# Software-pipelined prompt attention heads, and background tasks issued at ordinary scheduling priority

A Trainium2 kernel in Tile, reviewed for correctness before it was run.

## The reference

~~~python
import functools
import numpy as np
import jax
import jax.numpy as jnp
from jax import lax
D_MODEL = 2048
BATCH = 1
SEQ = 256
DEPTH = 1
DEC_BATCH = 8
DEC_SEQ = 4
PAST_LEN = 1024
PAGE_SIZE = 128
D_CONV = 1024
CONV_W = 3
N_HEADS = 16
N_KV_HEADS = 4
HEAD_DIM = 128
GROUP = N_HEADS // N_KV_HEADS
ROT_DIM = HEAD_DIM // 4
N_IDX_HEADS = 16
IDX_DIM = 64
IDX_ROT_DIM = IDX_DIM // 4
TOPK_MAX = 256
ROPE_THETA = 500000.0
D_FF = 5632
Q_BLOCK = 128
LN_EPS = 1e-5
DEEPNORM_ALPHA = (2.0 * DEPTH) ** 0.25
DEEPNORM_BETA = (8.0 * DEPTH) ** -0.25
D_Q = N_HEADS * HEAD_DIM
D_KV = N_KV_HEADS * HEAD_DIM
D_IQ = N_IDX_HEADS * IDX_DIM
SPLIT_SIZES = (D_CONV, D_CONV, D_CONV, D_Q, D_KV, D_KV, D_IQ, IDX_DIM, N_IDX_HEADS, D_MODEL, D_MODEL)
D_IN = sum(SPLIT_SIZES)
kernel_name = 'dsa_shortconv_parallel_hybrid_step'
def _layer_norm(x, g, b):
    xf = x.astype(jnp.float32)
    mu = jnp.mean(xf, axis=-1, keepdims=True)
    var = jnp.mean(jnp.square(xf - mu), axis=-1, keepdims=True)
    y = (xf - mu) * lax.rsqrt(var + LN_EPS) * g.astype(jnp.float32) + b.astype(jnp.float32)
    return y.astype(x.dtype)
def _partial_rope(x, pos, rot_dim):
    half = rot_dim // 2
    inv_freq = ROPE_THETA ** (-jnp.arange(half, dtype=jnp.float32) / half)
    ang = pos.astype(jnp.float32)[:, None] * inv_freq[None, :]
    cos = jnp.cos(ang)[None, :, None, :]
    sin = jnp.sin(ang)[None, :, None, :]
    xr = x[..., :rot_dim].astype(jnp.float32)
    x1, x2 = xr[..., :half], xr[..., half:]
    rot = jnp.concatenate([x1 * cos - x2 * sin, x2 * cos + x1 * sin], axis=-1).astype(x.dtype)
    return jnp.concatenate([rot, x[..., rot_dim:]], axis=-1)
def _causal_dwconv(u, hist, w):
    T = u.shape[1]
    ext = jnp.concatenate([hist, u], axis=1)
    y = ext[:, 0:T] * w[0]
    for j in range(1, CONV_W):
        y = y + ext[:, j:j + T] * w[j]
    return y, ext[:, -(CONV_W - 1):]
def _index_scores(iq, ik, iw):
    s = jnp.einsum('bthd,bsd->bths', iq, ik, preferred_element_type=jnp.float32)
    return jnp.einsum('bths,bth->bts', jax.nn.relu(s * IDX_DIM ** -0.5), iw.astype(jnp.float32))
def _gather_rows(rows, idx):
    return jax.vmap(lambda r, i: r[i])(rows, idx)
def _sparse_attend(q, k_sel, v_sel, valid):
    B, T = q.shape[:2]
    qg = q.reshape(B, T, N_KV_HEADS, GROUP, HEAD_DIM)
    logits = jnp.einsum('btkgd,btskd->btkgs', qg, k_sel, preferred_element_type=jnp.float32) * HEAD_DIM ** -0.5
    logits = jnp.where(valid[:, :, None, None, :], logits, -jnp.inf)
    p = jax.nn.softmax(logits, axis=-1).astype(v_sel.dtype)
    o = jnp.einsum('btkgs,btskd->btkgd', p, v_sel)
    return o.reshape(B, T, D_Q)
def _prompt_attention(q, k, v, iq, ik, iw):
    B, T = q.shape[:2]
    topk = min(TOPK_MAX, T // 4)
    key_pos = jnp.arange(T, dtype=jnp.int32)
    def block(i):
        start = i * Q_BLOCK
        qb = lax.dynamic_slice_in_dim(q, start, Q_BLOCK, axis=1)
        iqb = lax.dynamic_slice_in_dim(iq, start, Q_BLOCK, axis=1)
        iwb = lax.dynamic_slice_in_dim(iw, start, Q_BLOCK, axis=1)
        qpos = start + jnp.arange(Q_BLOCK, dtype=jnp.int32)
        scores = _index_scores(iqb, ik, iwb)
        scores = jnp.where((key_pos[None, :] <= qpos[:, None])[None], scores, -jnp.inf)
        _, idx = lax.top_k(scores, topk)
        valid = idx <= qpos[None, :, None]
        return _sparse_attend(qb, _gather_rows(k, idx), _gather_rows(v, idx), valid)
    out = lax.map(block, jnp.arange(T // Q_BLOCK, dtype=jnp.int32))
    return jnp.swapaxes(out, 0, 1).reshape(B, T, D_Q)
def _sample_attention(q, k, v, iq, ik, iw, cache_k, cache_v, cache_idx_k, page_table, layer):
    B, T = q.shape[:2]
    n_pages = PAST_LEN // PAGE_SIZE
    L = PAST_LEN + T
    topk = min(TOPK_MAX, L // 4)
    ik_past = cache_idx_k[layer, page_table].reshape(B, n_pages * PAGE_SIZE, IDX_DIM)
    ik_all = jnp.concatenate([ik_past, ik], axis=1)
    qpos = PAST_LEN + jnp.arange(T, dtype=jnp.int32)
    scores = _index_scores(iq, ik_all, iw)
    scores = jnp.where((jnp.arange(L, dtype=jnp.int32)[None, :] <= qpos[:, None])[None], scores, -jnp.inf)
    _, idx = lax.top_k(scores, topk)
    valid = idx <= qpos[None, :, None]
    in_past = (idx < PAST_LEN)[..., None, None]
    pidx = jnp.minimum(idx, PAST_LEN - 1)
    phys = jax.vmap(lambda pt, i: pt[i])(page_table, pidx // PAGE_SIZE)
    off = pidx % PAGE_SIZE
    nidx = jnp.clip(idx - PAST_LEN, 0, T - 1)
    k_sel = jnp.where(in_past, cache_k[layer, phys, off], _gather_rows(k, nidx))
    v_sel = jnp.where(in_past, cache_v[layer, phys, off], _gather_rows(v, nidx))
    return _sparse_attend(q, k_sel, v_sel, valid)
def _layer(x, pos, attend, conv_a_hist, ffn_hist, w_in, idx_k_norm_g, idx_k_norm_b, conv_a_w, w_a_out,
           w_attn_out, w_mix_out, ln1_g, ln1_b, w_up, w_gate, conv_ffn_w, conv_ffn_b, w_down, ln2_g, ln2_b):
    B, T, _ = x.shape
    z = jnp.einsum('btd,de->bte', x, w_in)
    points = [int(p) for p in np.cumsum(SPLIT_SIZES)[:-1]]
    cb, cc, ch, q, k, v, iq, ik, iw, ga, gb = jnp.split(z, points, axis=-1)
    y_conv, new_conv_a = _causal_dwconv(cc * ch, conv_a_hist, conv_a_w)
    y_a = jnp.einsum('btc,cd->btd', cb * y_conv, w_a_out)
    q = _partial_rope(q.reshape(B, T, N_HEADS, HEAD_DIM), pos, ROT_DIM)
    k = _partial_rope(k.reshape(B, T, N_KV_HEADS, HEAD_DIM), pos, ROT_DIM)
    v = v.reshape(B, T, N_KV_HEADS, HEAD_DIM)
    iq = _partial_rope(iq.reshape(B, T, N_IDX_HEADS, IDX_DIM), pos, IDX_ROT_DIM)
    ik = _partial_rope(_layer_norm(ik, idx_k_norm_g, idx_k_norm_b)[:, :, None, :], pos, IDX_ROT_DIM)[:, :, 0, :]
    iw = iw * N_IDX_HEADS ** -0.5
    y_b = jnp.einsum('bte,ed->btd', attend(q, k, v, iq, ik, iw), w_attn_out)
    m = jax.nn.sigmoid(ga) * y_a + jax.nn.sigmoid(gb) * y_b
    h = _layer_norm(DEEPNORM_ALPHA * x + jnp.einsum('btd,de->bte', m, w_mix_out), ln1_g, ln1_b)
    u = jnp.einsum('btd,df->btf', h, w_up)
    g = jnp.einsum('btd,df->btf', h, w_gate)
    uc, new_conv_ffn = _causal_dwconv(u, ffn_hist, conv_ffn_w)
    f = jnp.einsum('btf,fd->btd', jax.nn.gelu(uc + conv_ffn_b) * g, w_down)
    out = _layer_norm(DEEPNORM_ALPHA * h + f, ln2_g, ln2_b)
    return out, k, v, ik, new_conv_a, new_conv_ffn
def setup_inputs(seed: int = 0) -> dict:
    key = jax.random.key(seed)
    ks = jax.random.split(key, 26)
    n_pages = PAST_LEN // PAGE_SIZE
    n_phys = (DEC_BATCH * n_pages * 5) // 4
    def nrm(k, shape, scale):
        return jax.random.normal(k, shape, jnp.float32) * scale
    x_prompt = nrm(ks[0], (BATCH, SEQ, D_MODEL), 1.0)
    x_sample = nrm(ks[1], (DEC_BATCH, DEC_SEQ, D_MODEL), 1.0)
    cache_k = nrm(ks[2], (DEPTH, n_phys, PAGE_SIZE, N_KV_HEADS, HEAD_DIM), 1.0)
    cache_v = nrm(ks[3], (DEPTH, n_phys, PAGE_SIZE, N_KV_HEADS, HEAD_DIM), 1.0)
    cache_idx_k = nrm(ks[4], (DEPTH, n_phys, PAGE_SIZE, IDX_DIM), 1.0)
    state_conv_a = nrm(ks[5], (DEPTH, DEC_BATCH, CONV_W - 1, D_CONV), 1.0)
    state_conv_ffn = nrm(ks[6], (DEPTH, DEC_BATCH, CONV_W - 1, D_FF), 1.0)
    page_table = jax.random.permutation(ks[7], n_phys)[:DEC_BATCH * n_pages].reshape(DEC_BATCH, n_pages).astype(jnp.int32)
    col_scale = jnp.concatenate([
        jnp.ones((3 * D_CONV + D_Q + D_KV,), jnp.float32),
        jnp.full((D_KV,), DEEPNORM_BETA, dtype=jnp.float32),
        jnp.ones((D_IQ + IDX_DIM + N_IDX_HEADS + 2 * D_MODEL,), jnp.float32)])
    w_in = nrm(ks[8], (DEPTH, D_MODEL, D_IN), D_MODEL ** -0.5) * col_scale
    idx_k_norm_g = 1.0 + nrm(ks[9], (DEPTH, IDX_DIM), 0.02)
    idx_k_norm_b = nrm(ks[10], (DEPTH, IDX_DIM), 0.02)
    conv_a_w = nrm(ks[11], (DEPTH, CONV_W, D_CONV), CONV_W ** -0.5)
    w_a_out = nrm(ks[12], (DEPTH, D_CONV, D_MODEL), DEEPNORM_BETA * D_CONV ** -0.5)
    w_attn_out = nrm(ks[13], (DEPTH, D_Q, D_MODEL), DEEPNORM_BETA * D_Q ** -0.5)
    w_mix_out = nrm(ks[14], (DEPTH, D_MODEL, D_MODEL), DEEPNORM_BETA * D_MODEL ** -0.5)
    ln1_g = 1.0 + nrm(ks[15], (DEPTH, D_MODEL), 0.02)
    ln1_b = nrm(ks[16], (DEPTH, D_MODEL), 0.02)
    w_up = nrm(ks[17], (DEPTH, D_MODEL, D_FF), D_MODEL ** -0.5)
    w_gate = nrm(ks[18], (DEPTH, D_MODEL, D_FF), D_MODEL ** -0.5)
    conv_ffn_w = nrm(ks[19], (DEPTH, CONV_W, D_FF), CONV_W ** -0.5)
    conv_ffn_b = nrm(ks[20], (DEPTH, D_FF), 0.02)
    w_down = nrm(ks[21], (DEPTH, D_FF, D_MODEL), DEEPNORM_BETA * D_FF ** -0.5)
    ln2_g = 1.0 + nrm(ks[22], (DEPTH, D_MODEL), 0.02)
    ln2_b = nrm(ks[23], (DEPTH, D_MODEL), 0.02)
    return {'x_prompt': x_prompt, 'x_sample': x_sample, 'cache_k': cache_k, 'cache_v': cache_v,
            'cache_idx_k': cache_idx_k, 'state_conv_a': state_conv_a, 'state_conv_ffn': state_conv_ffn,
            'page_table': page_table, 'w_in': w_in, 'idx_k_norm_g': idx_k_norm_g, 'idx_k_norm_b': idx_k_norm_b,
            'conv_a_w': conv_a_w, 'w_a_out': w_a_out, 'w_attn_out': w_attn_out, 'w_mix_out': w_mix_out,
            'ln1_g': ln1_g, 'ln1_b': ln1_b, 'w_up': w_up, 'w_gate': w_gate, 'conv_ffn_w': conv_ffn_w,
            'conv_ffn_b': conv_ffn_b, 'w_down': w_down, 'ln2_g': ln2_g, 'ln2_b': ln2_b}
def reference(x_prompt, x_sample, cache_k, cache_v, cache_idx_k, state_conv_a, state_conv_ffn, page_table,
              w_in, idx_k_norm_g, idx_k_norm_b, conv_a_w, w_a_out, w_attn_out, w_mix_out, ln1_g, ln1_b,
              w_up, w_gate, conv_ffn_w, conv_ffn_b, w_down, ln2_g, ln2_b):
    bp, tp = x_prompt.shape[:2]
    bs, ts = x_sample.shape[:2]
    pos_p = jnp.arange(tp, dtype=jnp.int32)
    pos_s = PAST_LEN + jnp.arange(ts, dtype=jnp.int32)
    hp, hs = x_prompt, x_sample
    kp, vp, ikp, cap, cfp = [], [], [], [], []
    kss, vss, iks, cas, cfs = [], [], [], [], []
    for l in range(DEPTH):
        wts = (w_in[l], idx_k_norm_g[l], idx_k_norm_b[l], conv_a_w[l], w_a_out[l], w_attn_out[l], w_mix_out[l],
               ln1_g[l], ln1_b[l], w_up[l], w_gate[l], conv_ffn_w[l], conv_ffn_b[l], w_down[l], ln2_g[l], ln2_b[l])
        zero_a = jnp.zeros((bp, CONV_W - 1, D_CONV), hp.dtype)
        zero_f = jnp.zeros((bp, CONV_W - 1, D_FF), hp.dtype)
        hp, k1, v1, ik1, ca1, cf1 = _layer(hp, pos_p, _prompt_attention, zero_a, zero_f, *wts)
        kp.append(k1); vp.append(v1); ikp.append(ik1); cap.append(ca1); cfp.append(cf1)
        attend_s = functools.partial(_sample_attention, cache_k=cache_k, cache_v=cache_v,
                                     cache_idx_k=cache_idx_k, page_table=page_table, layer=l)
        hs, k2, v2, ik2, ca2, cf2 = _layer(hs, pos_s, attend_s, state_conv_a[l], state_conv_ffn[l], *wts)
        kss.append(k2); vss.append(v2); iks.append(ik2); cas.append(ca2); cfs.append(cf2)
    return (hp, hs, jnp.stack(kp), jnp.stack(vp), jnp.stack(ikp), jnp.stack(cap), jnp.stack(cfp),
            jnp.stack(kss), jnp.stack(vss), jnp.stack(iks), jnp.stack(cas), jnp.stack(cfs))
_drawn_inputs = setup_inputs
def setup_inputs(seed=0):
    import zlib
    import numpy as np
    out = dict(_drawn_inputs(seed))
    spreads = {}
    factors = {'cache_k': 4.304,
     'cache_v': 3.396,
     'cache_idx_k': 3.866,
     'ln1_b': 2.763,
     'conv_ffn_b': 8.0,
     'ln2_g': 2.829,
     'ln2_b': 2.878}
    for name, (base, spread) in spreads.items():
        noise = np.random.default_rng([zlib.crc32(name.encode()), seed]).standard_normal(out[name].shape)
        drawn = base * np.exp(spread * noise) if base else spread * noise
        out[name] = jnp.asarray(drawn.astype(out[name].dtype))
    for name, factor in factors.items():
        out[name] = (out[name] * factor).astype(out[name].dtype)
    return out
~~~

## The kernel before

This version passed the check below.

Parts that the change does not touch are left out, as marked.

~~~python
import numpy as np
from contextlib import ExitStack
import concourse.bass as bass
import concourse.tile as tile
from concourse import bacc, mybir
from concourse.bass_utils import run_bass_kernel_spmd
from concourse._compat import with_exitstack
F32 = mybir.dt.float32
F32R = mybir.dt.float32r
BF16 = mybir.dt.bfloat16
I32 = mybir.dt.int32
AF = mybir.ActivationFunctionType
ALU = mybir.AluOpType
AX = mybir.AxisListType
P = 128
T = 288
TP = 256
NB = 8
TS = 4
D = 2048
KD = 16
DC = 1024
DFF = 5632
KF = 44
NH = 16
NKV = 4
NPG = 8
NEW = 32
SL = 1024 + NEW
GP = 4
ALPHA = 2.0 ** 0.25
EPS = 1e-5
SCALE = 128.0 ** -0.5
BIG = -(2.0 ** 100)
FILL = -3.0e38
MARK = -3.4e38
CUT = -3.2e38
THETA = 5e5
C_B, C_C, C_H, C_Q, C_K, C_V, C_IQ, C_IK, C_GA, C_GB = (
    0, 1024, 2048, 3072, 5120, 5632, 6144, 7168, 7248, 9296)
CONST_LAYOUT = {}
def build_consts():
    parts = []
    pos = np.concatenate([np.arange(TP), np.tile(1024 + np.arange(TS), NB)]).astype(np.float32)
    def angles(half):
        e = (-np.arange(half, dtype=np.float32) / np.float32(half)).astype(np.float64)
        inv = (THETA ** e).astype(np.float32)
        ang = (pos[:, None] * inv[None, :]).astype(np.float32).astype(np.float64)
        return np.cos(ang).astype(np.float32), np.sin(ang).astype(np.float32)
    def add(name, a):
# ... lines 51 to 54 left out
        parts.append(full)
    add("ident", np.eye(P, dtype=np.float32))
    add("ones", np.ones((P, P), np.float32))
    c, s = angles(16)
# ... lines 59 to 79 left out
    for n in (8, GP):
        part = np.arange(P) * n // P
        add(f"hot{n}", (part[:, None] == np.arange(n)).astype(np.float32))
        add(f"row{n}", (np.arange(P) % (P // n)).astype(np.float32)[:, None])
    add("rowhl", np.array([[1, 0], [0, 1], [1, 0], [1, 0], [0, 1]], np.float32))
    return np.ascontiguousarray(np.concatenate(parts, 1))
CONSTS = build_consts()
IN_NAMES = ["x_prompt", "x_sample", "cache_k", "cache_v", "cache_idx_k", "state_conv_a", "state_conv_ffn",
# ... lines 88 to 90 left out
OUT_SHAPES = [(1, 256, 2048), (8, 4, 2048), (1, 1, 256, 4, 128), (1, 1, 256, 4, 128), (1, 1, 256, 64),
# ... lines 92 to 94 left out
def kernel_body(ctx: ExitStack, tc: tile.TileContext, ins, outs):
    nc = tc.nc
    PSUM = bass.MemoryType.PSUM
    (o_yp, o_ys, o_kp, o_vp, o_ikp, o_cap, o_cfp, o_ks, o_vs, o_iks, o_cas, o_cfs) = outs
    def pool(name, stack=None, bufs=1, **kw):
        return (stack or ctx).enter_context(tc.tile_pool(name=name, bufs=bufs, reuse_waits="tile", **kw))
# ... lines 101 to 104 left out
    PS = {}
    def psum_pools(a, b):
        st_ = ExitStack()
        PS["m"] = pool(f"pm{a}", st_, bufs=a, space=PSUM)
        PS["x"] = pool(f"px{b}", st_, bufs=b, space=PSUM)
        return st_
    ps_stack = [psum_pools(5, 3)]
    split_banks, banked = [], [False]
    def rebank(a, b):
        ps_stack[0].close()
# ... lines 115 to 120 left out
    def psx(shape, main=False):
        if main:
            t = PS["m"].tile([P, 512], F32, tag="m", name=nm("py"))
        else:
            t = PS["x"].tile([P, 512], F32, tag="x", name=nm("px"))
# ... lines 126 to 132 left out
    def big(dt=F32):
        return bigp.tile([P, KD, T], dt, tag="big", name=nm("big"))
    tt = nc.vector.tensor_tensor
    stt = nc.vector.scalar_tensor_tensor
    mm = nc.tensor.matmul
    tasks = []
    def chain(*gens):
        for g in gens:
            yield from g
    def both(g1, g2):
        gens = [[g1, 0.0], [g2, 0.0]]
        while gens:
            gens.sort(key=lambda x: x[1])
            try:
                c = next(gens[0][0])
                gens[0][1] += c
                yield c
            except StopIteration:
                gens.pop(0)
    boost = [1500]
    def pump(budget):
        while tasks and budget > 0:
            try:
                with tc.high_priority(boost[0]) if boost[0] else ExitStack():
                    budget -= next(tasks[0])
            except StopIteration:
                tasks.pop(0)
    def drain_tasks():
        while tasks:
            if split_banks:
                rebank(*split_banks.pop())
                banked[0] = True
            pump(1e9)
    WB = 4
    def stream(w2d, col0, widths, nk, act, evac, kc=2, rate=0.0, nt=T, pre=None):
        if split_banks:
            rebank(*split_banks.pop())
            banked[0] = True
        ncol = sum(widths)
        ps = [PS["m"].tile([P, 512], F32, tag="m", name=nm("pm")) for _ in widths]
        k = 0
        while k < nk:
# ... lines 175 to 177 left out
            raw = wp.tile([P, 1024], F32, tag="raw", bufs=4, name=nm("raw"))
            rv = raw[:, : n * ncol].rearrange("p (a c) -> p a c", c=ncol)
            nc.sync.dma_start(rv, w2d[k * P : (k + n) * P, col0 : col0 + ncol].rearrange("(a p) c -> p a c", p=P))
            half = max(1, 512 // ncol)
            for a0 in range(0, n, half):
                na = min(half, n - a0)
                part = raw[:, a0 * ncol : (a0 + na) * ncol]
                wh = wp.tile([P, 512], F32R, tag="wh", bufs=WB, name=nm("wh"))
                wl = wp.tile([P, 512], F32R, tag="wl", bufs=WB, name=nm("wl"))
                nc.scalar.copy(wh[:, : na * ncol], part)
                tt(out=wl[:, : na * ncol], in0=part, in1=wh[:, : na * ncol].bitcast(F32), op=ALU.subtract)
                off = 0
                for m, w in enumerate(widths):
                    o = ps[m][:w, :nt]
                    for a in range(na):
                        q = k + a0 + a
                        xh, xl = act(q)
                        c = a * ncol + off
                        mm(o, wh[:, c : c + w], xh, start=(q == 0), stop=False)
                        mm(o, wh[:, c : c + w], xl, start=False, stop=False)
                        mm(o, wl[:, c : c + w], xh, start=False, stop=(q == nk - 1))
                    off += w
            k += n
            if rate:
                pump(rate)
        for m, w in enumerate(widths):
            evac(m, ps[m][:w, :nt])
    def split(hi, lo, src):
        nc.scalar.copy(hi, src)
        tt(out=lo, in0=src, in1=hi.bitcast(F32), op=ALU.subtract)
    rt_stack = ExitStack()
    rtp = pool("rtp", rt_stack, side="right")
    xs_stack = ExitStack()
    xp = pool("xp", xs_stack, side="right")
    xpr = ins["x_prompt"][0]
# ... lines 213 to 215 left out
    cst = cp.tile([P, CONSTS.shape[1] - (off1 - off0)], F32, name="cst")
    rot = rtp.tile([P, off1 - off0], F32, name="rot")
    nc.sync.dma_start(cst[:, :P], ins["consts"][:, :P])
    def C(name, rows=P):
# ... lines 220 to 225 left out
        return cst[:rows, off : off + w]
    ident = C("ident")
    identb = cp.tile([P, P], BF16, name="identb")
    nc.vector.tensor_copy(identb, ident)
    epst = cp.tile([P, 1], F32, name="epst")
    nc.vector.memset(epst, EPS)
    ptab = xp.tile([P, 64], I32, name="ptab")
    nc.gpsimd.dma_start(ptab, ins["page_table"].rearrange("b j -> (b j)").partition_broadcast(P))
    ptf = xp.tile([P, 64], F32, name="ptf")
    nc.vector.tensor_copy(ptf, ptab)
    pidx = {}
    def page_index(n):
        m = 64 // n
        hot = xp.tile([P, 64], F32, tag="hot", name=nm("hot")).rearrange("p (m n) -> p m n", n=n)
        num = xp.tile([P, 32], F32, tag="num", name=nm("num"))[:, :m]
        pidx[n] = cp.tile([P, m], I32, name=f"pidx{n}")
        tt(out=hot, in0=ptf.rearrange("p (m n) -> p m n", n=n), in1=C(f"hot{n}")[:, None, :].to_broadcast([P, m, n]),
           op=ALU.mult)
        nc.vector.tensor_reduce(out=num, in_=hot, axis=AX.X, op=ALU.add)
        stt(out=pidx[n], in0=num, scalar=float(P // n), in1=C(f"row{n}").to_broadcast([P, m]), op0=ALU.mult, op1=ALU.add)
    def pages(dst, rows, n, i):
        nc.gpsimd.indirect_dma_start(out=dst, out_offset=None, in_=rows,
                                     in_offset=bass.IndirectOffsetOnAxis(ap=pidx[n][:, i : i + 1], axis=0))
    ikg = rtp.tile([P, 64], F32, name="ikg")
    ikb = rtp.tile([P, 64], F32, name="ikb")
    nc.gpsimd.dma_start(ikg, ins["idx_k_norm_g"][0].partition_broadcast(P))
    nc.gpsimd.dma_start(ikb, ins["idx_k_norm_b"][0].partition_broadcast(P))
    prow = xp.tile([P, 2, P], F32, name="prow")
# ... lines 254 to 260 left out
    PRM = (88, 96, 104, 0, 44, P, P + 44, P + 88, P + 104)
# ... lines 262 to 264 left out
    selb = cp.tile([P, NB, 32], BF16, name="selb")
    for i in range(4):
        o = slice(32 * i, 32 * i + 32)
        nc.vector.tensor_copy(selb[o].rearrange("p b (r t) -> p b r t", t=TS),
                              ident[o, o].rearrange("p (b t) -> p b t", t=TS)[:, :, None, :].to_broadcast([32, NB, 8, TS]))
# ... lines 270 to 296 left out
    bms = attp.tile([P, TP + NEW], BF16, name="bms")
    kn4 = attp.tile([32, 4, NKV, NEW], F32, name="kn4")
    vn = attp.tile([P, 512], F32, name="vn")
# ... lines 300 to 302 left out
    IQs = kvp.tile([P, NB, 2, 64], F32, name="IQs")
    nc.gpsimd.memset(IQs, 0.0)
    IKn = kvp.tile([64, NEW], F32, name="IKn")
# ... lines 306 to 314 left out
    IQ = big(F32R)
    mask_iq = [(i + 8) % 16 if i < 16 else i for i in range(32)]
    mask_q = [(i + 16) % 32 for i in range(32)]
    def evac_iq(base):
        def f(m, ps):
            h0 = 2 * (base + m)
            t0 = tp.tile([P, T], F32, tag="ta", bufs=3, name=nm("t0"))
            t1 = tp.tile([P, T], F32, tag="tb", bufs=2, name=nm("t1"))
# ... lines 323 to 337 left out
    prm = cp.tile([P, 2 * P], F32, name="prm")
# ... lines 339 to 344 left out
    iwt = kvp.tile([P, 3, 16], F32, name="iwt")
    IKh = kvp.tile([P, T], F32R, name="IKh")
    IKl = kvp.tile([P, T], F32R, name="IKl")
    Wb = kvp.tile([P, NB, 64], F32, name="Wb")
    def evac_ik(m, ps):
        t80 = tp.tile([80, T], F32, tag="ta", bufs=3, name=nm("t80"))
# ... lines 351 to 355 left out
        ikt = tp.tile([P, 3, 64], F32, tag="tb", bufs=2, name=nm("ikt"))
# ... lines 357 to 405 left out
    bmp = [kvp.tile([P, P * (tb + 1)], BF16, name=f"bmp{tb}") for tb in range(2)]
    def topk(work, rounds, n):
        for _ in range(rounds):
            m8 = tp.tile([P, 8], F32, tag="m8", bufs=2, name=nm("m8"))
# ... lines 410 to 413 left out
    def index_prompt():
        if True:
            ip = kvp
            acc = [ip.tile([P, P * (tb + 1)], F32, name=f"acc{tb}") for tb in range(2)]
            for tb in range(2):
                S = P * (tb + 1)
                ts_ = slice(tb * P, (tb + 1) * P)
                for hp in range(8):
# ... lines 422 to 426 left out
                    rl = ip.tile([P, 2, TP], F32, tag="rl", bufs=2, name=nm("rl"))
# ... lines 428 to 447 left out
    def index_sample():
        if True:
            ip = kvp
            acc = ip.tile([P, 288], F32, name="accs")
            st = ip.tile([P, NPG, 32], F32, name="sts")
            for b in range(NB):
                raw = ip.tile([P, 512], F32, tag="ri", bufs=2, name=nm("ri"))
# ... lines 455 to 458 left out
                kk = ip.tile([P, 4, P], F32, tag="kk", bufs=2, name=nm("kk"))
# ... lines 460 to 464 left out
                tmp = ip.tile([P, 4, 2, 64], F32, tag="tw", bufs=2, name=nm("tw"))
# ... lines 466 to 472 left out
            sn = ip.tile([NEW, 32], F32, name="snew")
            tmp = ip.tile([P, 512], F32, tag="tw", bufs=2, name=nm("tw"))[:NEW]
# ... lines 475 to 488 left out
            work = ip.tile([P, T], F32, name="work")
            S = ip.tile([P, TP], F32, name="tops")
# ... lines 491 to 498 left out
            X = ip.tile([64, TP], F32, name="mx")
            Z = ip.tile([64, TP], F32, name="mz")
            for u in range(2):
                o = slice(32 * u, 32 * u + 32)
                nc.vector.tensor_copy(Z[o], S[64 * u : 64 * u + 32])
                nc.vector.tensor_copy(X[o], S[64 * u + 32 : 64 * u + 64, ::-1])
            tt(out=X, in0=X, in1=Z, op=ALU.max)
            yield 1.0
            d = P
            while d:
                xa, za = (v.rearrange("p (a u d) -> p a u d", u=2, d=d) for v in (X, Z))
                tt(out=za[:, :, 0], in0=xa[:, :, 0], in1=xa[:, :, 1], op=ALU.max)
                tt(out=za[:, :, 1], in0=xa[:, :, 0], in1=xa[:, :, 1], op=ALU.min)
                X, Z = Z, X
                d //= 2
                yield 0.4
            thr = ip.tile([P, 1], F32, name="thr")
            nc.vector.tensor_copy(Z[0:32], X[32:64, ::-1])
            tt(out=Z[0:32], in0=Z[0:32], in1=X[0:32], op=ALU.max)
            nc.vector.tensor_reduce(out=thr[0:32], in_=Z[0:32], axis=AX.X, op=ALU.min)
            for q in range(1, 4):
                nc.vector.tensor_copy(thr[32 * q : 32 * q + 32], thr[0:32])
            above, equal = work, ip.tile([P, T], F32, name="equal")
            nc.vector.tensor_scalar(out=above, in0=acc, scalar1=thr, scalar2=None, op0=ALU.is_gt)
            nc.vector.tensor_scalar(out=equal, in0=acc, scalar1=thr, scalar2=None, op0=ALU.is_equal)
            cnt = ip.tile([P, 2], F32, name="cnt")
            base = ip.tile([P, 1], F32, name="base")
            nc.vector.tensor_reduce(out=cnt[:, 0:1], in_=above, axis=AX.X, op=ALU.add)
            nc.vector.tensor_reduce(out=cnt[:, 1:2], in_=equal, axis=AX.X, op=ALU.add)
            yield 1.0
            t4 = ip.tile([32, 4, 2], F32, name="t4")
            for q in range(4):
                nc.vector.tensor_copy(t4[:, q], cnt[32 * q : 32 * q + 32])
            nc.vector.tensor_reduce(out=base[0:32], in_=t4[:, :, 0], axis=AX.X, op=ALU.add)
            for q in range(1, 4):
                tt(out=t4[:, 0, 0:1], in0=base[0:32] if q == 1 else t4[:, 0, 0:1], in1=t4[:, q - 1, 1:2], op=ALU.add)
                nc.vector.tensor_copy(base[32 * q : 32 * q + 32], t4[:, 0, 0:1])
            rank = acc
            nc.vector.tensor_tensor_scan(out=rank, data0=equal, data1=equal, initial=base, op0=ALU.add, op1=ALU.bypass)
            nc.vector.tensor_scalar(out=rank, in0=rank, scalar1=256.0, scalar2=None, op0=ALU.is_le)
            tt(out=equal, in0=equal, in1=rank, op=ALU.mult)
            tt(out=above, in0=above, in1=equal, op=ALU.add)
# ... lines 541 to 549 left out
            yield 1.0
    tasks.append(index_prompt())
    sample_index = index_sample()
    def index_sample_part():
        for c in sample_index:
            if c is None:
                return
            yield c
    tasks.append(index_sample_part())
    kth_ = kvp.tile([P, NKV, TP], F32R, name="kh")
    ktl_ = kvp.tile([P, NKV, TP], F32R, name="kl")
    kst = scratch(0, [P, 3, 512])
    Vh = kvp.tile([P, 2, 512], F32R, name="Vh")
    Vl = kvp.tile([P, 2, 512], F32R, name="Vl")
    def rope(ps):
        t0 = tp.tile([P, T], F32, tag="ta", bufs=3, name=nm("r0"))
        t1 = tp.tile([32, T], F32, tag="tb", bufs=2, name=nm("r1"))
# ... lines 567 to 571 left out
        return t0
    def to_tokens(src, dst, kv):
        ps = psx([P, 3, P], True)
        for j in range(3):
            o = min(j * P, T - P)
            nc.tensor.transpose(ps[:, j], src[:, o : o + P], ident)
        nc.scalar.copy(dst[:, 0:2, kv * P : (kv + 1) * P], ps[:, 0:2])
        nc.scalar.copy(dst[:32, 2, kv * P : (kv + 1) * P], ps[96:, 2])
    def evac_k(m, ps):
        t0 = rope(ps)
        split(kth_[:, m], ktl_[:, m], t0[:, :TP])
        for j in range(4):
            nc.gpsimd.tensor_copy(kn4[:, j, m], t0[32 * j : 32 * j + 32, TP:T])
        to_tokens(t0, kst, m)
    def evac_v(m, ps):
        t0 = tp.tile([P, T], F32, tag="ta", bufs=3, name=nm("v0"))
# ... lines 588 to 596 left out
    vst = big().rearrange("p k t -> p (k t)")[:, :1536].rearrange("p (a b) -> p a b", b=512)
    stream(w_in, C_V, [128] * 4, KD, actx, evac_v, rate=R1)
    out_tokens(vst, o_vp, o_vs)
    split(Vh[:, 0:2], Vl[:, 0:2], vst[:, 0:2])
    nc.gpsimd.tensor_copy(vn[:32], vst[:32, 2])
    Qh, Ql = big(F32R), big(F32R)
    def evac_q(base):
        def f(m, ps):
            t0 = rope(ps)
            split(Qh[:, base + m], Ql[:, base + m], t0)
        return f
    for g in range(4):
        stream(w_in, C_Q + g * 512, [128] * 4, KD, actx, evac_q(4 * g), rate=R1)
    rt_stack.close()
    def attend_prompt():
        if True:
            ap_ = kvp
            for h in range(NH):
                kv = h // 4
                ps = psx([P, 384])
                for tb in range(2):
                    S = P * (tb + 1)
                    o = ps[:, tb * P : tb * P + S]
                    ts_ = slice(tb * P, (tb + 1) * P)
                    mm(o, Qh[:, h, ts_], kth_[:, kv, :S], start=True, stop=False)
                    mm(o, Qh[:, h, ts_], ktl_[:, kv, :S], start=False, stop=False)
                    mm(o, Ql[:, h, ts_], kth_[:, kv, :S], start=False, stop=False)
                    mm(o, identb, bmp[tb], start=False, stop=True)
                nmx = ap_.tile([P, 2], F32, tag="nmx", bufs=2, name=nm("nmx"))
                sm = ap_.tile([P, 2], F32, tag="sm", bufs=2, name=nm("sm"))
                pr = ap_.tile([P, 512], F32, tag="rl", bufs=2, name=nm("pr"))[:, :384]
                for tb in range(2):
                    o = ps[:, tb * P : tb * P + P * (tb + 1)]
                    nc.vector.tensor_reduce(out=nmx[:, tb : tb + 1], in_=o, axis=AX.X, op=ALU.max, negate=True)
                nc.vector.tensor_scalar(out=nmx, in0=nmx, scalar1=SCALE, scalar2=None, op0=ALU.mult)
                for tb in range(2):
                    o = slice(tb * P, tb * P + P * (tb + 1))
                    nc.scalar.activation(pr[:, o], ps[:, o], AF.Exp, bias=nmx[:, tb : tb + 1], scale=SCALE,
                                         accum_out=sm[:, tb : tb + 1])
                nc.vector.reciprocal(sm, sm)
                for tb in range(2):
                    o = slice(tb * P, tb * P + P * (tb + 1))
                    nc.vector.tensor_scalar(out=pr[:, o], in0=pr[:, o], scalar1=sm[:, tb : tb + 1], scalar2=None, op0=ALU.mult)
                yield 1.0
                pt = psx([P, 384])
                for i in range(3):
                    nc.tensor.transpose(pt[:, i * P : (i + 1) * P], pr[:, i * P : (i + 1) * P], ident)
                pth = ap_.tile([P, 512], F32R, tag="kk", bufs=2, name=nm("pth"))[:, :384]
                ptl = ap_.tile([P, 512], F32R, tag="tw", bufs=2, name=nm("ptl"))[:, :384]
                split(pth, ptl, pt)
                po = psx([P, TP])
                ks = slice(kv * P, (kv + 1) * P)
                for s_, (c, o) in enumerate(((slice(0, TP), slice(0, TP)), (slice(TP, 384), slice(P, TP)))):
                    mm(po[:, o], Vh[:, s_, ks], pth[:, c], start=(s_ == 0), stop=False)
                    mm(po[:, o], Vh[:, s_, ks], ptl[:, c], start=False, stop=False)
                    mm(po[:, o], Vl[:, s_, ks], pth[:, c], start=False, stop=(s_ == 1))
                split(Qh[:, h, :TP], Ql[:, h, :TP], po)
                yield 0.8
    ck = ins["cache_k"][0].rearrange("n (s r) k d -> (n s) (r k d)", r=GP)
    cv = ins["cache_v"][0].rearrange("n (s r) k d -> (n s) (r k d)", r=GP)
    def attend_sample():
        with ExitStack() as s:
            sp = pool("asp", s)
            flip = [0]
            def copy(dst, src):
                flip[0] ^= 1
                (nc.scalar.copy if flip[0] else nc.vector.tensor_copy)(dst, src)
            boost[0] = None
            qsum = sp.tile([P, NB, NH, TS], F32, name="qsum")
            qh, ql = (v[:, :, TP:T].bitcast(F32).rearrange("p h (b t) -> p h b t", t=TS) for v in (Qh, Ql))
            nc.gpsimd.tensor_tensor(out=qsum.rearrange("p b h t -> p h b t"), in0=qh, in1=ql, op=ALU.add)
            KT = sp.tile([P, NPG + 1, NKV, 4, 32], F32, name="KT")
            nc.gpsimd.tensor_copy(KT[:32, NPG].rearrange("p k j s -> p j k s"), kn4)
            def queries(b):
                QB = sp.tile([P, 4, NH * TS], F32, tag="QB", bufs=1, name=nm("QB"))
                for j in range(4):
                    for i in range(4):
                        nc.gpsimd.tensor_copy(QB[32 * i : 32 * i + 32, j],
                                              qsum[32 * j : 32 * j + 32, b].rearrange("p h t -> p (h t)"))
                return QB
            def gather(src, b, tag):
                out = []
                for c in range(2):
                    t = sp.tile([P, GP * 512], F32, tag=tag, bufs=2, name=nm(tag))
# ... lines 681 to 689 left out
            QB = queries(0)
# ... lines 691 to 696 left out
            for b in range(NB):
                ts_ = slice(TP + b * TS, TP + (b + 1) * TS)
                last = b == NB - 1
                if not last:
                    kr = gather(ck, b + 1, "kg")
                lg = [psx([P, TP + NEW]) for _ in range(4)]
                for i in range(4):
                    o = slice(32 * i, 32 * i + 32)
                    n = TP + NEW if i == 0 else TP
                    for kv in range(NKV):
                        mm(lg[i][32 * kv : 32 * kv + 32, :n], selb[o, b], bms[o, :n], start=True, stop=False)
                for j in range(4):
                    for i in range(4):
                        o = slice(32 * i, 32 * i + 32)
                        n = NPG + 1 if i == 0 else NPG
                        for kv in range(NKV):
                            mm(lg[i][32 * kv : 32 * kv + 16, : 32 * n].rearrange("p (n s) -> p n s", s=32),
                               QB[o, j, 16 * kv : 16 * kv + 16], KT[o, :n, kv, j], start=False, stop=(j == 3))
                yield 2.0
                yield 2.0
                L = sp.tile([P, NPG + 1, P], F32, tag="L", bufs=1, name=nm("L"))
                mx = sp.tile([P, 6], F32, tag="mx", bufs=1, name=nm("mx"))
                sm = sp.tile([P, 6], F32, tag="sm", bufs=2, name=nm("ssm"))
                nc.gpsimd.memset(L[:, NPG, NEW:], 0.0)
                for i in range(4):
                    nc.vector.tensor_reduce(out=mx[:, i : i + 1], in_=lg[i] if i == 0 else lg[i][:, :TP], axis=AX.X, op=ALU.max)
                nc.vector.tensor_reduce(out=mx[:, 4:5], in_=mx[:, 0:4], axis=AX.X, op=ALU.max, negate=True)
                nc.vector.tensor_scalar(out=mx[:, 5:6], in0=mx[:, 4:5], scalar1=SCALE, scalar2=None, op0=ALU.mult)
                yield 2.0
                for i in range(4):
                    nc.scalar.activation(L[:, :NPG, 32 * i : 32 * i + 32], lg[i][:, :TP].rearrange("p (k s) -> p k s", s=32),
                                         AF.Exp, bias=mx[:, 5:6], scale=SCALE, accum_out=sm[:, i : i + 1])
                nc.scalar.activation(L[:, NPG, :NEW], lg[0][:, TP:], AF.Exp, bias=mx[:, 5:6], scale=SCALE,
                                     accum_out=sm[:, 4:5])
                nc.vector.tensor_reduce(out=sm[:, 5:6], in_=sm[:, 0:5], axis=AX.X, op=ALU.add)
                nc.vector.reciprocal(sm[:, 5:6], sm[:, 5:6])
                yield 2.0
                if not last:
                    turn(kr, 0)
                yield 2.0
                for c in range(3):
                    n = min(4, NPG + 1 - 4 * c)
                    pp = psx([P, n, P])
                    for j in range(n):
                        nc.tensor.transpose(pp[:, j], L[:, 4 * c + j], ident)
                    copy(L[:, 4 * c : 4 * c + n], pp)
                if not last:
                    turn(kr, 1)
                    QB = queries(b + 1)
                yield 2.0
                po = psx([P, P])
                for j in (NPG, *range(NPG)):
                    v = vn if j == NPG else vr[j // GP][:, j % GP * 512 : j % GP * 512 + 512]
                    for kv in range(NKV):
                        o = slice(32 * kv, 32 * kv + 32)
                        mm(po[o], L[:, j, o], v[:, kv * P : (kv + 1) * P], start=(j == NPG), stop=(j == NPG - 1))
                if not last:
                    vr = gather(cv, b + 1, "vg")
                yield 2.0
                ov = L[:, 0]
                nc.vector.tensor_scalar(out=ov, in0=po, scalar1=sm[:, 5:6], scalar2=None, op0=ALU.mult)
                pf = psx([P, P])
                nc.tensor.transpose(pf, ov, ident)
                split(Qh[:, :, ts_].rearrange("p (k g) t -> p k g t", g=4),
                      Ql[:, :, ts_].rearrange("p (k g) t -> p k g t", g=4),
                      pf.rearrange("p (k u g t) -> p k u g t", u=2, g=4, t=TS)[:, :, 0])
                yield 2.0
    def close_kv():
        kv_stack.close()
        split_banks.append((4, 4))
        while not banked[0]:
            yield 1e9
    tasks.append(both(attend_prompt(), sample_index))
    tasks.append(close_kv())
    tasks.append(attend_sample())
    cv_stack = ExitStack()
    c4 = pool("c4", cv_stack, bufs=2, side="right")
    Y = big(F32R)
# ... lines 775 to 780 left out
    def hist_load(src, k0):
        hr = tp.tile([P, P], F32, tag="row", bufs=2, name=nm("hr"))
# ... lines 783 to 786 left out
        hs = tp.tile([P, 8, 16], F32, tag="hs", bufs=2, name=nm("hs"))
        nc.vector.tensor_copy(hs.rearrange("p k r -> p (k r)"), ps)
        return hs
    def conv_rows(gat, g, op_, os_):
        ps = psx([72, P], True)
        nc.tensor.transpose(ps, gat.rearrange("p r m -> p (r m)"), ident)
        st = tp.tile([72, P], F32, tag="row", bufs=2, name=nm("cst"))
# ... lines 794 to 803 left out
    for g in range(2):
        cb = c4.tile([P, 4, T], F32, tag="c4", name=nm("cb"))
        yc = c4.tile([P, 4, 306], F32, tag="c4", name=nm("yc"))
        gat = tp.tile([P, 18, 4], F32, tag="gat", bufs=1, name=nm("gat"))
# ... lines 808 to 811 left out
        def evac_h(m, ps):
            U = tp.tile([P, 306], F32, tag="U", name=nm("U"))
# ... lines 814 to 822 left out
        def evac_b(m, ps):
            t0 = tp.tile([P, T], F32, tag="ta", bufs=3, name=nm("yb"))
# ... lines 825 to 834 left out
    ma_d = dp.tile([P, KD, T], F32, name="ma_d")
    sb_d = dp.tile([P, KD, T], F32, name="sb_d")
    w_a = ins["w_a_out"][0]
    def gate(ps):
        t0 = tp.tile([P, T], F32, tag="ta", bufs=3, name=nm("th"))
# ... lines 840 to 842 left out
    for g in range(4):
        ya = c4.tile([P, 4, T], F32, tag="c4", name=nm("ya"))
# ... lines 845 to 853 left out
    for g in range(4):
        sg = c4.tile([P, 4, T], F32, tag="c4", name=nm("sg"))
# ... lines 856 to 860 left out
        for k in range(4 * g, 4 * g + 4):
            nc.vector.tensor_scalar(out=r[:, k], in0=xh[:, k].bitcast(F32), scalar1=ALPHA, scalar2=None, op0=ALU.mult)
            stt(out=r[:, k], in0=xl[:, k].bitcast(F32), scalar=ALPHA, in1=r[:, k], op0=ALU.mult, op1=ALU.add)
    drain_tasks()
# ... lines 865 to 868 left out
    for g in range(4):
        mac = c4.tile([P, 4, T], F32, tag="c4", name=nm("mac"))
        sbc = c4.tile([P, 4, T], F32, tag="c4", name=nm("sbc"))
        nc.gpsimd.dma_start(mac, ma_d[:, 4 * g : 4 * g + 4])
        nc.gpsimd.dma_start(sbc, sb_d[:, 4 * g : 4 * g + 4])
        def evac_o(m, ps):
            k = 4 * g + m
            t0 = tp.tile([P, T], F32, tag="ta", bufs=3, name=nm("mt"))
            tt(out=t0, in0=ps, in1=sbc[:, m], op=ALU.mult)
            tt(out=t0, in0=t0, in1=mac[:, m], op=ALU.add)
            split(mh[:, k], ml[:, k], t0)
        stream(w_o, g * 512, [128] * 4, KD, lambda k: (Qh[:, k], Ql[:, k]), evac_o)
    cv_stack.close()
    at_stack.close()
    ones = C("ones")
    fp = pool("fp", bufs=3)
    ln_stack = ExitStack()
    lnp = pool("lnp", ln_stack, side="right")
    def fbig(n):
        t = fp.tile([P, KD * 290], F32R, tag="fbig", name=nm("fb"))
# ... lines 889 to 891 left out
    h_d = dp.tile([P, KD, T], F32, name="h_d")
    lnt = lnp.tile([P, 6, T], F32, name="lnt")
    S1, Qs, sh, dl, rs, dr = (lnt[:, i] for i in range(6))
    for i in range(2):
        split(Gh[:, :, T + i], Gl[:, :, T + i], prm[:, PRM[7 + i] : PRM[7 + i] + KD])
    def acc(eng, total, k, v):
        if k == 0:
            eng.tensor_copy(total, v)
        else:
            eng.tensor_tensor(out=total, in0=total, in1=v, op=ALU.add)
    def add_r(k, ps):
        tt(out=r[:, k], in0=ps, in1=r[:, k], op=ALU.add)
    def centre(k):
        last = k == KD - 1
        (nc.vector if last else nc.gpsimd).tensor_tensor(out=r[:, k], in0=r[:, k], in1=sh, op=ALU.subtract)
        acc(nc.gpsimd, S1, k, r[:, k])
        sq = tp.tile([P, T], F32, tag="tb", bufs=2, name=nm("sq"))
        nc.scalar.activation(sq, r[:, k], AF.Square)
        acc(nc.vector if last else nc.gpsimd, Qs, k, sq)
        nc.scalar.activation(Gh[:, k, :T], r[:, k], AF.Identity, scale=prm_col(7, k))
        stt(out=Gl[:, k, :T], in0=r[:, k], scalar=prm_col(7, k), in1=Gh[:, k, :T].bitcast(F32),
            op0=ALU.mult, op1=ALU.subtract)
# ... lines 914 to 920 left out
    stream(w_m, 0, [128] * 4, KD, actm, evac_m0)
    ps = psx([P, T])
    mm(ps, ones, S1, start=True, stop=True)
    nc.scalar.activation(sh, ps, AF.Copy, scale=1.0 / 512.0)
    for k in range(4):
        centre(k)
# ... lines 927 to 931 left out
    def norm1():
        p1 = psx([P, T])
        mm(p1, ones, S1, start=True, stop=True)
        p2 = psx([P, T])
        mm(p2, ones, Qs, start=True, stop=True)
        nc.scalar.activation(dl, p1, AF.Copy, scale=1.0 / D)
        nc.scalar.activation(rs, dl, AF.Square)
        stt(out=rs, in0=p2, scalar=1.0 / D, in1=rs, op0=ALU.mult, op1=ALU.subtract)
        nc.scalar.activation(rs, rs, AF.Sqrt, bias=epst, scale=1.0)
        nc.vector.reciprocal(rs, rs)
        tt(out=dr, in0=dl, in1=rs, op=ALU.mult)
        yield 1.0
        for k in range(KD):
            nc.gpsimd.tensor_tensor(out=r[:, k], in0=r[:, k], in1=dl, op=ALU.subtract)
            stt(out=r[:, k], in0=r[:, k], scalar=prm_col(7, k), in1=rs, op0=ALU.mult, op1=ALU.mult)
            nc.scalar.activation(r[:, k], r[:, k], AF.Identity, bias=prm_col(8, k))
            nc.scalar.copy(hh[:, k], r[:, k])
            nc.gpsimd.tensor_tensor(out=hl[:, k], in0=r[:, k], in1=hh[:, k].bitcast(F32), op=ALU.subtract)
            if k % 4 == 3:
                nc.gpsimd.dma_start(h_d[:, k - 3 : k + 1], r[:, k - 3 : k + 1])
            yield 1.0
    boost[0] = None
    tasks.append(norm1())
    ge_stack = ExitStack()
    gp = pool("gp", ge_stack)
    at = []
    w_u, w_g = ins["w_up"][0], ins["w_gate"][0]
    def at_tile(k):
        if k % 8 == 0:
            at.append(big(F32R) if k < 24 else fbig(T))
    def acta(k):
        return at[k // 8][:, k % 8], at[k // 8][:, 8 + k % 8]
    for g in range(11):
        gat = tp.tile([P, 18, 4], F32, tag="gat", bufs=1, name=nm("gatf"))
        if g % 2 == 0:
            k0 = min(4 * g, KF - 8)
            hs = hist_load(ins["state_conv_ffn"], k0)
        ge = []
        def unshift(ps):
            wgb = tp.tile([P, 2], F32, tag="wgb", name=nm("wgb"))
            nc.vector.tensor_copy(wgb, ps[:, T : T + 2])
            t0 = tp.tile([P, T], F32, tag="ta", bufs=3, name=nm("u0"))
            t1 = tp.tile([P, T], F32, tag="tb", bufs=2, name=nm("u1"))
# ... lines 975 to 978 left out
        def evac_u(m, ps):
            k = 4 * g + m
            U = tp.tile([P, 306], F32, tag="U", name=nm("U"))
            fill_hist(U, hs, k - k0)
            if g == 0:
                t0, t1 = unshift(ps)
                tt(out=U[:, 2:258], in0=t0[:, :TP], in1=t1[:, :TP], op=ALU.subtract)
                tt(out=sview(U, 2, 4), in0=sam(t0), in1=sam(t1), op=ALU.subtract)
            else:
                nc.scalar.copy(U[:, 2:258], ps[:, :TP])
                nc.scalar.copy(sview(U, 2, 4), sam(ps))
            gather_rows(gat, m, U)
            y = gp.tile([P, 306], F32, tag="ge", bufs=4, name=nm("ge"))
# ... lines 992 to 997 left out
        def evac_g(m, ps):
# ... lines 999 to 1003 left out
            t0 = tp.tile([P, T], F32, tag="ta", bufs=3, name=nm("ag"))
# ... lines 1005 to 1007 left out
            ah, al = acta(k)
            split(ah, al, t0)
        acth = lambda k: (hh[:, k], hl[:, k])
        def rows(k):
            if k == 4:
                conv_rows(gat, g, o_cfp, o_cfs)
        if g == 0:
# ... lines 1015 to 1018 left out
            ln_stack.close()
        else:
            stream(w_u, g * 512, [128] * 4, KD, acth, evac_u)
            stream(w_g, g * 512, [128] * 4, KD, acth, evac_g, pre=rows)
# ... lines 1023 to 1028 left out
    gbr = op.tile([5, D], F32R, name="gbr")
# ... lines 1030 to 1034 left out
    nc.gpsimd.tensor_tensor(out=z01[:5, 0], in0=row5, in1=gbr.bitcast(F32), op=ALU.subtract)
    nc.gpsimd.tensor_scalar(out=z01[:5, 1], in0=gbr.bitcast(F32), scalar1=hl5[:, 0:1], scalar2=None, op0=ALU.mult)
    stt(out=gbr, in0=z01[:5, 0], scalar=hl5[:, 1:2], in1=z01[:5, 1], op0=ALU.mult, op1=ALU.add)
    res, late = {}, []
    warm = op.tile([P, 1], F32, name="warm")
    def residual(g):
        hq = op.tile([P, 2, T], F32, tag="hq", bufs=2, name=nm("hq"))
        nc.gpsimd.dma_start(hq, h_d[:, 2 * g : 2 * g + 2])
        res[g] = hq
    def add_r2(k, ps):
        t0 = tp.tile([P, T], F32, tag="ta", bufs=3, name=nm("r2"))
        stt(out=t0, in0=res[k // 2][:, k % 2], scalar=ALPHA, in1=ps, op0=ALU.mult, op1=ALU.add)
        if k % 2 and k < 13:
            residual(k // 2 + 2)
        tk = psx([P, 3, P])
        sl = slice(k * P, (k + 1) * P)
        for j in range(3):
            n = min(P, T - j * P)
            nc.tensor.transpose(tk[:n, j], t0[:, j * P : j * P + n], ident)
        for j in range(3):
            n = min(P, T - j * P)
            nc.vector.bn_stats(out=st2[:n, j, k], in_=tk[:n, j])
        def scaled():
            c, o = k // 4, k % 4 * P
            tt(out=z01[:, :, sl], in0=tk[:, 0:2], in1=gbc[:, None, sl].to_broadcast([P, 2, P]), op=ALU.mult)
            tt(out=z2[32 * c : 32 * c + 32, o : o + P], in0=tk[:32, 2], in1=gbc[:32, sl], op=ALU.mult)
        if k == KD - 1:
# ... lines 1062 to 1073 left out
    mv = op.tile([P, 3, 2], F32, name="mv2")
    rstd = op.tile([P, 3, 1], F32, name="rstd")
    mr = op.tile([P, 3, 5], F32, name="mr")
    mrh = op.tile([P, 3, 1], F32R, name="mrh")
    mrt = op.tile([5, T], F32R, name="mrt")
    rs4 = op.tile([P, 1], F32, name="rs4")
# ... lines 1080 to 1113 left out
def build(arrays):
# ... lines 1115 to 1117 left out
    for n, a in arrays.items():
        ins[n] = nc.dram_tensor(f"in_{n}_dram", a.shape, mybir.dt.from_np(a.dtype), kind="ExternalInput").ap()
        in_map[f"in_{n}_dram"] = a
    outs = [nc.dram_tensor(f"out_{i}_dram", s, F32, kind="ExternalOutput").ap() for i, s in enumerate(OUT_SHAPES)]
# ... lines 1122 to 1131 left out
~~~

## The change

The prompt attention generator is reordered so that the value product of one head is issued after the logits and softmax of the next. This gives TensorE independent work while the transposed probabilities are being split into high and low parts. Each head's `pth` and `ptl` are carried in `last` to a helper `values`, and a final call finishes head 15. The `boost` priority around background tasks is removed, so they are scheduled at ordinary priority, and the yield costs become 1.2 to set the new pace.

~~~diff
--- before.py
+++ after.py
@@ -148,14 +148,12 @@
                 gens[0][1] += c
                 yield c
             except StopIteration:
                 gens.pop(0)
-    boost = [1500]
     def pump(budget):
         while tasks and budget > 0:
             try:
-                with tc.high_priority(boost[0]) if boost[0] else ExitStack():
-                    budget -= next(tasks[0])
+                budget -= next(tasks[0])
             except StopIteration:
                 tasks.pop(0)
     def drain_tasks():
         while tasks:
@@ -608,51 +606,57 @@
     for g in range(4):
         stream(w_in, C_Q + g * 512, [128] * 4, KD, actx, evac_q(4 * g), rate=R1)
     rt_stack.close()
     def attend_prompt():
-        if True:
-            ap_ = kvp
-            for h in range(NH):
-                kv = h // 4
-                ps = psx([P, 384])
-                for tb in range(2):
-                    S = P * (tb + 1)
-                    o = ps[:, tb * P : tb * P + S]
-                    ts_ = slice(tb * P, (tb + 1) * P)
-                    mm(o, Qh[:, h, ts_], kth_[:, kv, :S], start=True, stop=False)
-                    mm(o, Qh[:, h, ts_], ktl_[:, kv, :S], start=False, stop=False)
-                    mm(o, Ql[:, h, ts_], kth_[:, kv, :S], start=False, stop=False)
-                    mm(o, identb, bmp[tb], start=False, stop=True)
-                nmx = ap_.tile([P, 2], F32, tag="nmx", bufs=2, name=nm("nmx"))
-                sm = ap_.tile([P, 2], F32, tag="sm", bufs=2, name=nm("sm"))
-                pr = ap_.tile([P, 512], F32, tag="rl", bufs=2, name=nm("pr"))[:, :384]
-                for tb in range(2):
-                    o = ps[:, tb * P : tb * P + P * (tb + 1)]
-                    nc.vector.tensor_reduce(out=nmx[:, tb : tb + 1], in_=o, axis=AX.X, op=ALU.max, negate=True)
-                nc.vector.tensor_scalar(out=nmx, in0=nmx, scalar1=SCALE, scalar2=None, op0=ALU.mult)
-                for tb in range(2):
-                    o = slice(tb * P, tb * P + P * (tb + 1))
-                    nc.scalar.activation(pr[:, o], ps[:, o], AF.Exp, bias=nmx[:, tb : tb + 1], scale=SCALE,
-                                         accum_out=sm[:, tb : tb + 1])
-                nc.vector.reciprocal(sm, sm)
-                for tb in range(2):
-                    o = slice(tb * P, tb * P + P * (tb + 1))
-                    nc.vector.tensor_scalar(out=pr[:, o], in0=pr[:, o], scalar1=sm[:, tb : tb + 1], scalar2=None, op0=ALU.mult)
-                yield 1.0
-                pt = psx([P, 384])
-                for i in range(3):
-                    nc.tensor.transpose(pt[:, i * P : (i + 1) * P], pr[:, i * P : (i + 1) * P], ident)
-                pth = ap_.tile([P, 512], F32R, tag="kk", bufs=2, name=nm("pth"))[:, :384]
-                ptl = ap_.tile([P, 512], F32R, tag="tw", bufs=2, name=nm("ptl"))[:, :384]
-                split(pth, ptl, pt)
-                po = psx([P, TP])
-                ks = slice(kv * P, (kv + 1) * P)
-                for s_, (c, o) in enumerate(((slice(0, TP), slice(0, TP)), (slice(TP, 384), slice(P, TP)))):
-                    mm(po[:, o], Vh[:, s_, ks], pth[:, c], start=(s_ == 0), stop=False)
-                    mm(po[:, o], Vh[:, s_, ks], ptl[:, c], start=False, stop=False)
-                    mm(po[:, o], Vl[:, s_, ks], pth[:, c], start=False, stop=(s_ == 1))
-                split(Qh[:, h, :TP], Ql[:, h, :TP], po)
-                yield 0.8
+        ap_ = kvp
+        def values(kv, h, pth, ptl):
+            po = psx([P, TP])
+            ks = slice(kv * P, (kv + 1) * P)
+            for s_, (c, o) in enumerate(((slice(0, TP), slice(0, TP)), (slice(TP, 384), slice(P, TP)))):
+                mm(po[:, o], Vh[:, s_, ks], pth[:, c], start=(s_ == 0), stop=False)
+                mm(po[:, o], Vh[:, s_, ks], ptl[:, c], start=False, stop=False)
+                mm(po[:, o], Vl[:, s_, ks], pth[:, c], start=False, stop=(s_ == 1))
+            split(Qh[:, h, :TP], Ql[:, h, :TP], po)
+        last = None
+        for h in range(NH):
+            kv = h // 4
+            ps = psx([P, 384])
+            for tb in range(2):
+                S = P * (tb + 1)
+                o = ps[:, tb * P : tb * P + S]
+                ts_ = slice(tb * P, (tb + 1) * P)
+                mm(o, Qh[:, h, ts_], kth_[:, kv, :S], start=True, stop=False)
+                mm(o, Qh[:, h, ts_], ktl_[:, kv, :S], start=False, stop=False)
+                mm(o, Ql[:, h, ts_], kth_[:, kv, :S], start=False, stop=False)
+                mm(o, identb, bmp[tb], start=False, stop=True)
+            nmx = ap_.tile([P, 2], F32, tag="nmx", bufs=2, name=nm("nmx"))
+            sm = ap_.tile([P, 2], F32, tag="sm", bufs=2, name=nm("sm"))
+            pr = ap_.tile([P, 512], F32, tag="rl", bufs=2, name=nm("pr"))[:, :384]
+            for tb in range(2):
+                o = ps[:, tb * P : tb * P + P * (tb + 1)]
+                nc.vector.tensor_reduce(out=nmx[:, tb : tb + 1], in_=o, axis=AX.X, op=ALU.max, negate=True)
+            nc.vector.tensor_scalar(out=nmx, in0=nmx, scalar1=SCALE, scalar2=None, op0=ALU.mult)
+            for tb in range(2):
+                o = slice(tb * P, tb * P + P * (tb + 1))
+                nc.scalar.activation(pr[:, o], ps[:, o], AF.Exp, bias=nmx[:, tb : tb + 1], scale=SCALE,
+                                     accum_out=sm[:, tb : tb + 1])
+            nc.vector.reciprocal(sm, sm)
+            for tb in range(2):
+                o = slice(tb * P, tb * P + P * (tb + 1))
+                nc.vector.tensor_scalar(out=pr[:, o], in0=pr[:, o], scalar1=sm[:, tb : tb + 1], scalar2=None, op0=ALU.mult)
+            if last:
+                values(*last)
+            yield 1.2
+            pt = psx([P, 384])
+            for i in range(3):
+                nc.tensor.transpose(pt[:, i * P : (i + 1) * P], pr[:, i * P : (i + 1) * P], ident)
+            pth = ap_.tile([P, 512], F32R, tag="kk", bufs=2, name=nm("pth"))[:, :384]
+            ptl = ap_.tile([P, 512], F32R, tag="tw", bufs=2, name=nm("ptl"))[:, :384]
+            split(pth, ptl, pt)
+            last = (kv, h, pth, ptl)
+            yield 1.2
+        values(*last)
+        yield 1.2
     ck = ins["cache_k"][0].rearrange("n (s r) k d -> (n s) (r k d)", r=GP)
     cv = ins["cache_v"][0].rearrange("n (s r) k d -> (n s) (r k d)", r=GP)
     def attend_sample():
         with ExitStack() as s:
@@ -660,9 +664,8 @@
             flip = [0]
             def copy(dst, src):
                 flip[0] ^= 1
                 (nc.scalar.copy if flip[0] else nc.vector.tensor_copy)(dst, src)
-            boost[0] = None
             qsum = sp.tile([P, NB, NH, TS], F32, name="qsum")
             qh, ql = (v[:, :, TP:T].bitcast(F32).rearrange("p h (b t) -> p h b t", t=TS) for v in (Qh, Ql))
             nc.gpsimd.tensor_tensor(out=qsum.rearrange("p b h t -> p h b t"), in0=qh, in1=ql, op=ALU.add)
             KT = sp.tile([P, NPG + 1, NKV, 4, 32], F32, name="KT")
@@ -949,9 +952,8 @@
             nc.gpsimd.tensor_tensor(out=hl[:, k], in0=r[:, k], in1=hh[:, k].bitcast(F32), op=ALU.subtract)
             if k % 4 == 3:
                 nc.gpsimd.dma_start(h_d[:, k - 3 : k + 1], r[:, k - 3 : k + 1])
             yield 1.0
-    boost[0] = None
     tasks.append(norm1())
     ge_stack = ExitStack()
     gp = pool("gp", ge_stack)
     at = []
~~~

## The check

The check is the build for the chip, then a run in the instruction-level simulator with its race detector on. The run must end, and the outputs must be finite and agree with the reference within bounds. The ways it can end:

A. it passes
B. a data race: two accesses to the same memory (SBUF, PSUM or DRAM) that nothing orders, a PSUM bank conflict among them
C. a semaphore race: a wait that different increments can meet, or an increment or clear that is not ordered with a wait and can change what the wait sees
D. deadlock or hang: instructions wait on each other for ever, whether the build finds the cycle, the simulator stops, or the run times out
E. NaN or inf turns up in an output or on the way
F. wrong values: finite, but they differ from the reference by more than the check allows
G. a read of memory that was never written or still holds another tile's data, or an access out of bounds
H. the build refuses the kernel: no space, an operand or instruction that the hardware rules do not allow, or a check of the builder such as low-precision accumulation
I. the chip stops the program with an error

## The review, before the run

**Probability tiles carried across yields (`kk`, `tw`, 2 slots each).** This is the real new hazard. Previously `pth` and `ptl` were written and consumed in one segment. Now `last = (kv, h, pth, ptl)` holds them over `yield 1.2`, while `both(attend_prompt(), sample_index)` may run steps of `index_sample`, which uses the same tags.

Within attention alone, head h's pair is written in its second segment. It is read by `values(*last)` in the first segment of h+1, before `pth(h+1)` is written. At most one pair is live, so two slots suffice.

A deadlock needs two `kk` or two `tw` tiles from `index_sample` between those points. The second would wait for `values(h)` if the first still held its slot. The `po` of `values(h)` would in turn queue behind that step's own `psx` tiles in tag `x`.

The per-batch `kk` and `tw` tiles belong to the scoring loop. `index_sample_part` runs the generator up to its `None` before `both` starts. The visible remainder (merge network, threshold, `equal`, `cnt`, `t4`, scan) allocates neither tag. A lone `tw` from the `sn` block would also fit: it takes the spare slot, and `ptl(h+1)` takes the slot that `values(h)` freed. The `None` line is not shown, but a split ahead of the long VectorE top-k chain fits the structure. If the split were inside the scoring loop, its `kk` and `tw` tiles would share the tags with the carried pair.

**Other SBUF tags.** `pr` (`rl`, 2 slots) was already held across one yield. Its transposes are still issued before the next `pr`, and `index_prompt`, the other `rl` user, has finished. `nmx` and `sm` are consumed within their segment.

**PSUM tag `x`, 3 banks.** The order becomes ps0, pt0, ps1, po0, pt1, ps2, po1, and so on. `ps(h+1)` is consumed by both reductions and both Exp activations before `po(h)` is requested. `pt` is consumed by `split(pth, ptl, pt)` before the yield. `po` is consumed by the split in `values`. No attention PSUM tile crosses a yield, so every request finds a bank in issue order. Streams use tag `m`, which is untouched.

**Accumulation groups.** Each `psx` tile has its own bank. The Trainium skill's page "PSUM — Partial Sum Buffer" says a starting matmul clears the written-bits of the whole bank on its quadrants. Interleaving `ps(h+1)` with `po(h)` therefore cannot disturb either. The two `tb` groups inside `ps` still run one after the other. The `po` flags and column slices match the version that passed.

**In-place Q.** `split(Qh[:, h, :TP], Ql[:, h, :TP], po)` now runs after the logits of h+1. Those read only row h+1, and row h was read one head earlier. Sample columns `TP:T` are untouched. `w_o` reads Q after `drain_tasks()`.

**Coverage.** `if last:` skips the first trip and gives 15 calls. The trailing `values(*last)` is the sixteenth. `kv` and `h` travel in the tuple, so head 4 does not mix its KV group with head 3's. The last call precedes generator exhaustion, hence `kv_stack.close()` in `close_kv`.

**Pace.** Attention cost rises from 16 × 1.8 = 28.8 to 16 × 2.4 + 1.2 = 39.6, so `close_kv` comes later. If it is reached only in `drain_tasks`, its `1e9` yield returns control, `rebank` runs, and pumping resumes. The left pool `asp` still opens after `kvp` closes. `c4` is on the right.

**Priority removal.** The sample attention after its first segment and `norm1` already ran without the boost. Dependencies and slot order do not come from priority. An issue order that can run serially leaves no slot cycle. All three uses of `boost` are gone, so no name is left dangling.

**Numerics and uninitialised reads.** The operations and operands per head are identical, and no new region is read.

The place that deserves least trust is the sharing of `kk`/`tw` between the carried tiles and `sample_index`.

Chances: A 0.86, B 0.01, C 0.01, D 0.07, E 0.01, F 0.02, G 0.01, H 0.01, I 0.00.

Forecast: A.

## The result

The version passed the check. It also gave the right result on a Trainium2 chip.

## Which parts matter

Each of these was run through the same check:

- the change without its part at lines 152 to 152 (from `boost = [1500]`) of the kernel before: passed the check
- the change without its part at lines 612 to 654 (from `if True:`) of the kernel before: passed the check

## Why

**Carried probability tiles.** The new lifetime is that of `pth` and `ptl`, which `last = (kv, h, pth, ptl)` now keeps over a yield. Tags `kk` and `tw` have two slots each. In code order, the pair of head h is written, then read by `values(*last)` in the first half of head h+1, and only after that is the pair of h+1 allocated. One pair is live at a time within attention.

The other user of these tags in the printed code is `index_sample`. `index_sample_part` consumes the generator up to its `None`. Tasks run from `tasks[0]` in turn, so `both(attend_prompt(), sample_index)` resumes it only afterwards. In the printed code after that generator's `snew` block, neither tag is allocated. Where the `None` falls is in an unprinted line. The passing build and run show that whatever does interleave fits.

The slip to fear is a longer delay. If `values` ran three heads late from the same point of the loop, `pth` of h+2 would find both slots held by h and h+1, and the reader that frees a slot would come later in code. That was not run.

**PSUM.** Tag `x` has three banks from `psum_pools(5, 3)`. The issue order is ps, pt, next ps, po, next pt. The reductions and the Exp activations that read the next head's `ps` are issued before the `psx` call in `values`. `split(pth, ptl, pt)` and `split(Qh[:, h, :TP], Ql[:, h, :TP], po)` end the other two lifetimes before a yield.

Each tile has its own bank, so the starting matmul of one head's logits cannot clear the written-bits of another head's value product. The Trainium skill's page "PSUM — Partial Sum Buffer" limits that clearing to the bank and quadrants written.

**In-place Q.** `values` overwrites row h after the logits of row h+1 have been issued. The logits of row h were issued a head earlier and nothing later in attention reads row h, so what is left to check is the indices. They are right, because `kv` and `h` are arguments taken from the tuple. Had the helper used the loop's own `h`, it would have overwritten the next head's row. Had it used the loop's `kv`, head 3 would have used the KV group of head 4.

**Coverage.** `if last:` skips the first head, which leaves 15 calls, and the trailing `values(*last)` is the sixteenth. Without it, head 15 would keep its query in the prompt columns of `Qh` and `Ql`, a finite wrong value. The last call comes before the generator ends, and therefore before `kv_stack.close()` in `close_kv`.

**Priority.** The run without the part at lines 612 to 654 keeps the old attention order with the boost removed, and it passed. Issuing the tasks at ordinary priority thus passes the check by itself.

The other run restores line 152. Read by its printed range, that is only the list `boost = [1500]`, which nothing then reads, so it says nothing about priority. The new attention order under the old boost was not run.

**Not settled.** No run isolates the `kk`/`tw` sharing, and nothing shown says how close the schedule comes to using every slot. No timing is shown, so whether the reordering helps speed is open.

## On a chip

A simulator pass leaves open real timing; as for the PSUM written-bits inherited from an earlier kernel, the page "PSUM — Partial Sum Buffer" says these persist. In the code, the prompt attention groups open with `start=True`, so they do not depend on inherited bits. The stated right result on a Trainium2 chip supports this for the runs made there.

## The review in hindsight

The forecast of A was right. The step that decided it was the lifetime count: "It is read by `values(*last)` in the first segment of h+1, before `pth(h+1)` is written. At most one pair is live, so two slots suffice." Together with the bank order "ps0, pt0, ps1, po0, pt1" it closed the two resource risks of the reordering within attention itself.

The review was also right to call the `kk`/`tw` sharing the weakest place and to tie it to the unprinted `None`. It could have tightened this from printed code: `both` adds each yielded value with `gens[0][1] += c`, so a second `None` after the split would raise a type error. There is at most one phase change.

One sentence is broader than its support: "An issue order that can run serially leaves no slot cycle." It was offered as a general rule about the scheduler. What supports it for this kernel is the run with the old attention order and the boost removed, which passed.

## What to carry to other kernels

When a loop is software-pipelined, list each tile that now lives across the new boundary and check in code order that its last reader comes before the tag needs that slot again, counting other users of the tag. Check that the delayed stage takes its indices from the carried tuple, and that the first and last trips give the full number of calls. For PSUM, check that interleaved accumulation groups sit in different banks or in different quadrants of one bank, because a starting matmul clears the written-bits of the whole bank on its quadrants. When an edit also changes scheduling priority, a run with only that part kept shows whether it passes the check by itself.
